# A change to a kernel

A Trainium2 kernel in raw Bass. Each change is traced through the code before it is run; then its result is given, and at the end why.

## The inputs

From the reference program:

~~~python
D_MODEL = 1024
BATCH = 1
SEQ = 512
DEPTH = 1
N_META = 16
EPS = 1e-6
DA_HEADS = 4
DA_HEAD_DIM = 64
DA_V_DIM = 2 * DA_HEAD_DIM
DA_WIDTH = DA_HEADS * DA_V_DIM
ROPE_THETA = 500000.0
ROPE_DIM = DA_HEAD_DIM // 4
Q_BLOCK = 128
GLA_HEADS = 4
GLA_DK = 64
GLA_DV = 128
GLA_WIDTH = GLA_HEADS * GLA_DV
GLA_GATE_RANK = 16
GLA_TAU = 16.0
GLA_CHUNK = 64
MIX_WIDTH = DA_WIDTH + GLA_WIDTH
IN_SIZES = (DA_HEADS * 2 * DA_HEAD_DIM, DA_HEADS * 2 * DA_HEAD_DIM, DA_WIDTH, GLA_HEADS * GLA_DK, GLA_HEADS * GLA_DK, GLA_WIDTH, GLA_WIDTH, GLA_GATE_RANK, GLA_GATE_RANK)
IN_WIDTH = sum(IN_SIZES)
PEER_HEADS = 8
PEER_NKEYS = 128
PEER_EXPERTS = PEER_NKEYS * PEER_NKEYS
PEER_KEY_DIM = 128
PEER_TOPK = 16
PEER_BLOCK = 256
POOL_WINDOWS = (2, 4, 8, 16)
POOL_GROUPS = len(POOL_WINDOWS)
POOL_WIDTH = D_MODEL
POOL_GROUP = POOL_WIDTH // POOL_GROUPS
SGU_CHUNK = 128
SGU_WIDTH = D_MODEL
SGU_HEADS = 8
SGU_HEAD_DIM = SGU_WIDTH // SGU_HEADS
N_BRANCHES = 2
D_FF = 2816
CONV_WIDTH = 3
def setup_inputs(seed=0):
    out = dict(first_inputs(seed))
    for name, value in second_inputs(seed + 1).items():
        if name != "x":
            out[name + "_2"] = value
    return out
def setup_inputs(seed=0):
    import zlib
    import numpy as np
    out = dict(_drawn_inputs(seed))
    spreads = {}
    factors = {'da_subln_w': 9.078,
     'gla_gate_b_f': 2.71,
     'gla_gate_b_b': 2.886,
     'gla_norm_w': 12.014,
     'final_norm_w': 7.257,
     'pool_scale_2': 8.485,
     'sgu_norm_2': 30.489,
     'b_spatial_2': 10.177,
     'conv_b_2': 4.41,
     'ple_norm_2': 200.0,
     'ln2_w': 12.604,
     'ffn_norm_2': 3.987}
    for name, (base, spread) in spreads.items():
        noise = np.random.default_rng([zlib.crc32(name.encode()), seed]).standard_normal(out[name].shape)
        drawn = base * np.exp(spread * noise) if base else spread * noise
        out[name] = jnp.asarray(drawn.astype(out[name].dtype))
    for name, factor in factors.items():
        out[name] = (out[name] * factor).astype(out[name].dtype)
    return out
~~~

## The kernel

This version passes the check below. Parts that the changes do not touch are left out, as marked.

~~~python
from contextlib import ExitStack
import concourse.bass as bass
import numpy as np
from concourse import mybir
P = 128
D = 1024
KC = D // P
T = 512
TT = T // P
M = 16
TM = T + M
HEADS = 4
DH = 64
# ... lines 14 to 26 left out
GS = 16.0
ISW = 1.0 / WS
# ... lines 29 to 48 left out
for _name, _n in (("ln1", 8), ("ln2", 8), ("final1", 8), ("mixn", 8), ("pscale", 8), ("sgun", 8), ("ffnn", 8),
                  ("plen", 8), ("final2", 8), ("convw", 6 * FC), ("convb", 2 * FC), ("subln", 1), ("glan", 1),
# ... lines 51 to 53 left out
NVEC = _at
# ... lines 55 to 91 left out
def build(nc, io, out):
# ... lines 93 to 95 left out
    with ctx:
        def sem(name):
            return ctx.enter_context(nc.semaphore(name))
        WORDS = 53200
        arena = ctx.enter_context(nc.sbuf_tensor("arena", [P, WORDS], f32))
        psum = ctx.enter_context(nc.psum_tensor("psum", [P, 8 * 512], f32))
        class Region:
            def __init__(self, start):
                self.at = self.top = start
            def take(self, n, dt=f32):
# ... lines 106 to 109 left out
                return v if dt is f32 else v.bitcast(dt)
        def v3(ap, a):
            return ap.rearrange("p (a b) -> p a b", a=a)
        def bank(b, n=512, off=0):
            return psum[:, b * 512 + off:b * 512 + off + n]
# ... lines 115 to 127 left out
        vec = base.take(NVEC)
# ... lines 129 to 140 left out
        X = v3(base.take(KC * TM), KC)
# ... lines 142 to 173 left out
        E = v3(Region(x_parts + HEADS * TM // 2).take(2 * T), 2)
        r = Region(first_end)
        E = [E[:, 0, :], E[:, 1, :], r.take(T)]
# ... lines 177 to 212 left out
        own_tok = psum[:, 6 * 512:8 * 512]
# ... lines 214 to 265 left out
        prw = v3(r.take(2 * T), 2)
# ... lines 267 to 269 left out
        pgs = v3(r.take(KC * T), KC)
        yout = v3(r.take(KC * T), KC)
# ... lines 272 to 304 left out
        inv_done, spread_done = sem("inv_done"), sem("spread_done")
        xn_done, xh_done, xl_done = sem("xn_done"), sem("xh_done"), sem("xl_done")
        squares_added = sem("squares_added")
        NORMS = ("ln1", "ln2", "mixn", "ffnn", "plen", "final2")
        ADDED = {"ln1": (3, 7), "ln2": (0, 5), "ffnn": (0, 5), "final2": (0, 5)}
        def roots_table(i):
            nc.scalar.activation(small[:, 48 + i:49 + i], EPSC, ACT.Sqrt)
        class Norm:
            def __init__(self, name, b, sums=None):
                self.i = NORMS.index(name)
                self.b, self.sums = b, b if sums is None else sums
                self.w, self.meta, self.double = VEC[name], name == "ln1", name == "mixn"
                self.cut = name != "final2"
                self.cols = TM if self.meta else T
                self.tiles = TT + 1 if self.meta else TT
                self.n = 2 * TT if self.double else self.tiles
                self.lo, self.hi = ADDED.get(name, (KC, KC))
                self.before = sum(ADDED[x][1] - ADDED[x][0] for x in NORMS[:self.i] if x in ADDED)
                self.sq = nsq1 if self.meta else nsq
                self.squares = xsq if self.double else self.sq
                self.std = (nstd1 if self.meta else nstd)[:, 0:self.n]
                self.inv = (ninv1 if self.meta else ninv)[:, 0:self.n]
# ... lines 327 to 333 stand in the diff
                    act.wait_ge(std_done, self.i + 1)
                    nc.scalar.activation(self.inv, self.std, ACT.Sqrt).then_inc(inv_done, 1)
                else:
                    act.wait_ge(ss_done, self.i + 1)
                    nc.scalar.activation(self.std, bank(self.sums, self.n), ACT.Sqrt, bias=EPSC,
                                         scale=1.0 / D).then_inc(std_done, 1)
                meanwhile()
                if self.cut:
                    for c in range(KC):
                        act.wait_ge(xn_done, self.i * KC + c + 1)
                        nc.scalar.activation(xh[:, c, 0:self.cols], self.sq[:, c, 0:self.cols],
                                             ACT.Copy).then_inc(xh_done, 1)
            def sum(self, pe, c):
                first = c == 0
# ... lines 348 to 361 left out
                    last.then_inc(ss_done, 1)
            def add_squares(self, eng, op):
                for c in range(self.lo + 1, self.hi + 1):
                    eng.wait_ge(sq_act, self.i * KC + c + 1)
                    if c > self.lo + 1:
                        eng.wait_ge(squares_added, self.before + c - self.lo - 1)
                    op.tensor_tensor(self.sq[:, self.lo, 0:self.cols], self.sq[:, self.lo, 0:self.cols],
                                     self.sq[:, c, 0:self.cols], ALU.add).then_inc(squares_added, 1)
            def spread(self, pe):
                pe.wait_ge(inv_done, self.i + 1)
                for at, b in ((TT, self.b), (0, self.b - 1)) if self.double else ((0, self.b),):
                    for t in range(self.tiles):
                        rows = P if t < TT else M
                        last = nc.tensor.matmul(psum[:, b * 512 + t * P:b * 512 + t * P + rows],
                                                self.inv[0:rows, at + t:at + t + 1].to_broadcast([rows, P]),
                                                ident[0:rows, 0:rows], start=True, stop=True)
                    last.then_inc(spread_done, 1)
            def dve(self, dve, dst=None, done=None, meanwhile=lambda: None):
                if self.double:
                    dve.wait_ge(ss_done, self.i + 1)
                    s1, s2 = (bank(self.sums, self.n)[:, j:self.n:2] for j in range(2))
                    dchain.link(nc.vector.tensor_scalar(moments[:, 0:TT], s1, EPS, None, ALU.add))
                    dchain.link(nc.vector.scalar_tensor_tensor(out=moments[:, TT:2 * TT], in0=moments[:, 0:TT], scalar=EPS,
                                                               in1=s2, op0=ALU.mult, op1=ALU.add))
                    nc.vector.reciprocal(self.std, moments).then_inc(std_done, 1)
                else:
                    dve.wait_ge(std_done, self.i + 1)
                    nc.vector.reciprocal(self.inv, self.std).then_inc(inv_done, 1)
# ... lines 390 to 396 stand in the diff
                        nc.vector.scalar_tensor_tensor(
# ... lines 398 to 404 stand in the diff
            def wait_cut(self, pe, c=KC - 1):
                pe.wait_ge(xl_done, self.i * KC + c + 1)
        EPSC = small[:, 0:1]
        NLAM = small[:, 1:2]
        SUBW = small[:, 2:3]
        LAMP = small[:, 4:6]
        LAME = small[:, 6:8]
        nmx = small[:, 8:12]
        zs = small[:, 12:16]
        rzs = small[:, 16:24]
        vss = small[:, 24:32]
        vrs = small[:, 32:40]
        PSC = small[:, 56:64]
        one = ones[:, 0:1]
# ... lines 419 to 421 left out
        def cut_high(act, g, s):
            act.wait_ge(slab_in[s], g * 16 + 16)
            wait(act, slab_done, g * SLOTS + (s + 1 - SLOTS))
            nc.scalar.activation(wh[:, s, :], wraw[:, s, :], ACT.Copy, scale=WS).then_inc(high_cut, 1)
        def cut_high_scaled(act, g, s):
            act.wait_ge(slab_in[s], g * 16 + 16)
            wait(act, slab_done, g * SLOTS + (s + 1 - SLOTS))
            nc.scalar.activation(wh[:, s, :], wraw[:, s, :], ACT.Copy, scale=WS).then_inc(slab_read, 1)
            act.wait_ge(slab_read, g * SLOTS + (s + 1 - LOW_POOL))
            nc.scalar.activation(wraw[:, s, :], wraw[:, s, :], ACT.Copy, scale=WS).then_inc(high_cut, 1)
# ... lines 432 to 438 left out
        class Cuts:
            def __init__(self, eng, cut):
                self.eng, self.cut, self.n = eng, cut, 0
            def upto(self, n):
                while self.n <= min(n, N_END - 1):
                    self.cut(self.eng, self.n // SLOTS, slot(self.n))
                    self.n += 1
            def ahead(self, g, s):
                s += SLOTS - 1
                self.cut(self.eng, g + s // SLOTS, s % SLOTS)
# ... lines 449 to 465 left out
        def chunk(pe, n, sl, ps, sh=None, slo=None, kc=KC, meta=None, norm=None, half=None, cols=T):
            sh = xh if sh is None else sh
            slo = xl if slo is None else slo
            pe.wait_ge(low_cut, n + 1)
            for c in range(kc) if half is None else range(half * kc // 2, (half + 1) * kc // 2):
                if norm is not None:
# ... lines 472 to 474 left out
                if meta is not None:
                    last = parts(meta, *a, sh[:, c, T:TM], slo[:, c, T:TM], c == 0, c == kc - 1)
# ... lines 477 to 522 left out
        act_in = [sem(f"act_in{i}") for i in range(GRP)]
        g_stored, g_in = [sem(f"g_stored{i}") for i in range(2)], [sem(f"g_in{i}") for i in range(2)]
        gelu_out, gated_out, a_cut, expert_done, acc_out = (sem("gelu_out"), sem("gated_out"), sem("a_cut"),
                                                       sem("expert_done"), sem("acc_out"))
        own_turned, own_acted = sem("own_turned"), sem("own_acted")
        own_in = [sem(f"own_in{i}") for i in range(ROWS)]
        own_dotted, own_added = sem("own_dotted"), sem("own_added")
        a_high = sem("a_high")
        final1_out = sem("final1_out")
        pads, small_in = sem("pads"), sem("small_in")
        psc_out, window_out, y_out_, y_high = sem("psc_out"), sem("window_out"), sem("y_out_"), sem("y_high")
        WIN_STEPS = [sum((KC - 1 - i) // 2 + 1 for i in range(p)) for p in range(KC + 1)]
        zpool_out, pool_cut, y_cut = sem("zpool_out"), sem("pool_cut"), sem("y_cut")
        v_out, vsq_out, v_normed = sem("v_out"), sem("vsq_out"), sem("v_normed")
# ... lines 537 to 545 stand in the diff
        def pairs(x, odd):
            at = T if odd else P
            return A_at[x].rearrange("p (a b) -> p a b", a=2)[:, :, at:at + P]
        def expo(n, rows=P):
            b = 6 + n % 2 if n >= 2 else 1 + 2 * n
            return psum[0:rows, b * 512:(b + 1) * 512]
        def need_level_free(eng, h, li):
            if li <= NS:
                eng.wait_ge(lev_done, (h - 1) * len(UNITS) + UNITS.index(li) + 1)
            else:
                eng.wait_ge(wide_done, h)
        def opposite(first, second, s, side):
            n = T // (2 * s)
            gap = second.offset - first.offset + (s if side == 0 else -s)
# ... lines 560 to 562 left out
        def _(sp):
            sp.dma_start(X[:, :, T:TM], io["metaT"]).then_inc(meta_in, 16)
            for i in range(XL):
                c = slice(i * KC // XL, (i + 1) * KC // XL)
                sp.dma_start(X[:, c, 0:T], io["xT"][:, c, :]).then_inc(x_in[i], 16)
                if i == 0:
                    sp.dma_start(pick, io["pick"]).then_inc(picks_in, 16)
                    sp.dma_start(ident, io["ident"]).then_inc(picks_in, 16)
            sp.dma_start(vec, io["vec"]).then_inc(vecs_in, 16)
            for s in range(SLOTS):
                sp.dma_start(wraw[:, s, :], io["w"][s]).then_inc(slab_in[s], 16)
            for dst, name in ((ones, "ones"), (iota, "iota"), (perm, "perm"), (masks, "masks"), (ropec, "ropec"),
                              (ropes, "ropes"), (icnt, "icnt"), (io16, "io16"), (w2[0:DH], "w2"), (wz, "wz"),
                              (steps, "steps"), (strip8, "strip8")):
                sp.dma_start(dst, io[name]).then_inc(consts_in, 16)
            def slabs(lo, hi):
                with sp.Fori(lo // SLOTS, hi // SLOTS) as g:
                    for s in range(SLOTS):
                        sp.wait_ge(low_cut, g * SLOTS + (s + 1 - SLOTS))
                        sp.dma_start(wraw[:, s, :], io["w"][bass.ds(g * SLOTS + s, 1)].rearrange(
                            "a p n -> p (a n)")).then_inc(slab_in[s], 16)
            slabs(SLOTS, N_WO)
            for s in range(SLOTS):
                sp.wait_ge(lev_done, (HEADS - 1) * len(UNITS) + 1 + max(UNITS.index(2 * s), UNITS.index(2 * s + 1)))
                sp.dma_start(wraw[:, s, :], io["w"][N_WO + s]).then_inc(slab_in[s], 16)
            slabs(N_WO + SLOTS, N_PQ + SLOTS)
            sp.wait_ge(res_out, KC)
            sp.dma_start(keysT, io["keysT"]).then_inc(keys_in, 16)
            slabs(N_PQ + SLOTS, N_U + TAIL_AT // SLOTS * SLOTS + 2 * SLOTS)
            sp.wait_ge(g_done, GT * OCT * 2)
            for s in range(SLOTS):
                n = N_U + TAIL_AT // SLOTS * SLOTS + 2 * SLOTS + s
                sp.wait_ge(low_cut, n + 1 - SLOTS)
                sp.dma_start(wraw[:, s, :], io["w"][n]).then_inc(slab_in[s], 16)
            for s in range(GRP):
                sp.dma_start(vraw[:, s, :], io["v"][NK - GRP + s]).then_inc(vslab_in[s], 16)
            sp.wait_ge(g_stored[0], (GD + 1) // 2 * 16)
            sp.wait_ge(g_stored[1], GD // 2 * 16)
            def load_group(g, par, first=False):
                wait(sp, gated_out, (g - 1) * GRP)
                at = NK - GRP if first else (g - 1) * GRP
                sp.dma_start(GB[par], gmat[:, :, bass.ds(at * NT, GRP * NT)].rearrange(
# ... lines 605 to 607 left out
                for s in range(GRP):
                    sp.wait_ge(vlow_cut, g * GRP + (s + 1 - GRP))
                    sp.dma_start(vraw[:, s, :], io["v"][bass.ds(at + s, 1)].rearrange(
                        "a p n -> p (a n)")).then_inc(vslab_in[s], 16)
                    if not isinstance(g, int) or g > 1:
                        sp.wait_ge(gated_out, g * GRP + (s + 1 - GRP))
                    sp.wait_ge(act_stored[s], (g - 1) * 16 + 16)
                    sp.dma_start(act_s[:, s, :], early[bass.ds(at + s, 1)].rearrange(
                        "a p n -> p (a n)")).then_inc(act_in[s], 16)
            load_group(0, 0, first=True)
            load_group(1, 1)
            with sp.Fori(0, GROUPS // 2 - 2) as o:
                load_group(o * 2 + 2, 0)
                load_group(o * 2 + 3, 1)
            load_group(GROUPS - 2, 0)
            slabs(N_POOL, N_POOL + SLOTS)
            load_group(GROUPS - 1, 1)
            sp.wait_ge(acc_out, KC)
            sp.dma_start(wsT, io["wsT"]).then_inc(small_in, 16)
# ... lines 627 to 636 stand in the diff
        def _(pe):
            pe.wait_ge(picks_in, 32)
            n1 = Norm("ln1", 6)
            for c in range(KC):
                n1.sum(pe, c)
            pe.wait_ge(lam_step, 1)
            nc.tensor.matmul(bank(2, 2), pick[0:DH, TT:TT + 1].to_broadcast([DH, P]), LAMP[0:DH, :], start=True,
                             stop=True).then_inc(lam_step, 1)
            n1.spread(pe)
            def rope_swap(n):
                if n == 0:
                    pe.wait_ge(consts_in, 192)
                pe.wait_ge(rope_in, n + 1)
                src = q[:, n, :] if n < HEADS else k[:, n - HEADS, 0:T]
# ... lines 651 to 656 left out
            for n in range(N_Q, N_V):
# ... lines 658 to 661 left out
                elif n > N_Q + 1:
                    if n == N_Q + 2:
                        pe.wait_ge(lam_step, 3)
                    chunk(pe, n, slot(n), bank(n % 4), meta=bank(4 + n % 2, M) if n >= N_K else None)
# ... lines 666 to 668 left out
            for part in range(2):
# ... lines 670 to 673 left out
                for g in range(4):
                    n = N_V + 4 * part + g
                    pe.wait_ge(low_cut, n + 1)
                    for c in range(2):
                        w_h, w_l = wslab(slot(n), c, 512)
                        for t in range(5):
# ... lines 680 to 683 left out
                            last = parts(psum[0:P if t < TT else M, b * 512:(b + 1) * 512],
# ... lines 685 to 689 left out
            for c in range(KC):
                a = wzh[:, c, :], wzl[:, c, :]
                parts(psum[0:DH, 2 * 512:3 * 512], *a, xh[:, c, 0:T], xl[:, c, 0:T], c == 0, c == KC - 1)
                last = parts(psum[0:DH, 3 * 512:3 * 512 + M], *a, xh[:, c, T:TM], xl[:, c, T:TM], c == 0,
# ... lines 694 to 696 left out
            for n in range(N_GQ, N_GR):
# ... lines 698 to 700 left out
                chunk(pe, n, slot(n), bank((0, 1, 2, 1)[i]), meta=bank(0, M, (i - 2) * M) if n >= N_GK else None)
                if i == 0:
                    pe.wait_ge(z_out, 3)
                    for t in (TT, *range(TT)):
                        rows, cols = (P, slice(t * P, (t + 1) * P)) if t < TT else (M, slice(T, TM))
                        b = 4 + t if t < TT else 3
                        nc.tensor.matmul(psum[0:rows, b * 512:(b + 1) * 512], z32[0:DH, cols],
                                         w2[0:DH].rearrange("p h d -> p (h d)"), start=True,
                                         stop=True).then_inc(gate_mm, 1)
            def scores(turn):
                h, t = divmod(turn, TT)
                for c in range(2):
# ... lines 713 to 718 left out
                    nc.tensor.matmul(psum[:, at - half:at], a, k[rows, h, 0:half], start=True, stop=True)
                    nc.tensor.matmul(psum[:, at:at + half], a, k[rows, h, half:TM], start=True,
                                     stop=True).then_inc(score_done, 1)
            def turn_over(turn):
# ... lines 723 to 732 left out
                nc.tensor.transpose(psum[0:M, 6 * 512 + par * P:6 * 512 + (par + 1) * P],
# ... lines 734 to 831 left out
            for h in range(HEADS):
# ... lines 833 to 876 left out
                nc.tensor.matmul(psum[0:M, 2 * 512:3 * 512], KTm[0:DH, h, :], QTm[0:DH, :], start=True,
# ... lines 878 to 885 left out
            n2 = Norm("ln2", 3)
# ... lines 887 to 972 left out
            n4 = Norm("mixn", 7, sums=0)
# ... lines 974 to 1068 left out
            n5 = Norm("ffnn", 7)
# ... lines 1070 to 1105 left out
            n6 = Norm("plen", 0)
            for c in range(KC):
                n6.sum(pe, c)
            pe.wait_ge(p_cut, 2)
# ... lines 1110 to 1120 left out
            n7 = Norm("final2", 0)
            for n in range(N_PG, N_END):
# ... lines 1123 to 1130 left out
                if i:
                    n7.sum(pe, i - 1)
            n7.sum(pe, KC - 1)
            n7.spread(pe)
        @block.scalar
        def _(act):
# ... lines 1137 to 1139 left out
            n1 = Norm("ln1", 6)
# ... lines 1141 to 1149 left out
            for n in range(N_Q, N_V):
                cuts.upto(n + 3)
                act.wait_ge(slab_done, n + 1)
                if n < N_K:
                    nc.scalar.activation(q[:, n, :], bank(n % 4), ACT.Copy, scale=ISW / 8).then_inc(rope_in, 1)
                else:
                    nc.scalar.activation(k[:, n - N_K, T:TM], bank(4 + n % 2, M), ACT.Copy, scale=ISW)
                    nc.scalar.activation(k[:, n - N_K, 0:T], bank(n % 4), ACT.Copy, scale=ISW).then_inc(rope_in, 1)
            act.wait_ge(consts_in, 192)
            nc.scalar.activation(wzh.rearrange("p a b -> p (a b)"), wz, ACT.Copy, scale=WS).then_inc(wz_cut, 1)
            for part in range(2):
                cuts.upto(N_V + 4 * part + 7)
                act.wait_ge(slab_done, N_V + 4 * part + 4)
                dst = (dv, gv)[part]
                for t in range(5):
                    rows = P if t < TT else M
                    b = value_bank(part, t)
                    nc.scalar.activation(dst[0:rows, t, :], psum[0:rows, b * 512:(b + 1) * 512], ACT.Copy,
                                         scale=ISW).then_inc(values_out, 1)
            act.wait_ge(z_done, 1)
            act.wait_ge(pool_step, 2)
            nc.scalar.activation(z32[0:M, 0:T], psum[0:M, 2 * 512:3 * 512], ACT.Copy, scale=ISW).then_inc(z_out, 1)
            nc.scalar.activation(z32[32:32 + M, 1:T], psum[32:32 + M, 2 * 512:3 * 512 - 1], ACT.Copy,
                                 scale=ISW).then_inc(z_out, 1)
            nc.scalar.activation(z32[0:M, T:TM], psum[0:M, 3 * 512:3 * 512 + M], ACT.Copy,
                                 scale=ISW).then_inc(z_out, 1)
            def gated_out_of(n):
                cuts.upto(n + 3)
                act.wait_ge(slab_done, n + 1)
                for c in range(2):
                    rows = slice(DH * c, DH * (c + 1))
                    for half in range(2):
                        d = slice(DH * half, DH * (half + 1))
                        if n < N_GK:
                            last = nc.scalar.activation(gq[d, 2 * (n - N_GQ) + c, :], bank(n - N_GQ)[rows], ACT.Copy,
                                                        scale=ISW / 8)
                        else:
                            last = nc.scalar.activation(gk[d, 2 * (n - N_GK) + c, 0:T], bank(2 - (n - N_GK))[rows],
                                                        ACT.Copy, scale=ISW)
                return last
            def gate_tile(t):
                return (P, bank(4 + t)) if t < TT else (M, psum[0:M, 3 * 512:4 * 512])
# ... lines 1192 to 1198 left out
            for t in tiles_in:
                rows, _ = gate_tile(t)
                chain.link(nc.scalar.activation(gtmp[0:rows, t, :], gtmp[0:rows, t, :], ACT.Exp, scale=-1.0))
# ... lines 1202 to 1206 left out
            for i, t in enumerate(tiles_in):
                rows, _ = gate_tile(t)
                act.wait_ge(gate_out, i + 1)
                nc.scalar.activation(gTh[0:rows, t, :], gT[0:rows, t, :], ACT.Copy, scale=GS).then_inc(gate_act, 1)
            gated_out_of(N_GK + 1)
            for h in range(HEADS):
                for half in range(2):
                    last = nc.scalar.activation(gk[DH * half:DH * (half + 1), h, T:TM],
                                                bank(0, M, h // 2 * M)[DH * (h % 2):DH * (h % 2 + 1)], ACT.Copy,
                                                scale=ISW)
            last.then_inc(proj_out, 1)
            def turn_exp(turn):
                for c in range(2):
# ... lines 1220 to 1223 left out
                    nc.scalar.activation(pr[:, u % 4, :], psum[:, (2 * c + 1) * 512 - TM // 2:(2 * c + 1) * 512 + TM // 2], ACT.Exp,
# ... lines 1225 to 1227 left out
            for n in range(N_GR, N_WO):
                act.wait_ge(slab_done, n + 1)
                nc.scalar.activation(sgr[:, n - N_GR, :], bank(4 + n - N_GR), ACT.Tanh, scale=ISW / 2).then_inc(sig_out, 1)
                if 1 <= n - N_GR <= 2:
                    turn_exp(n - N_GR - 1)
            def turn_copy(turn):
# ... lines 1234 to 1237 left out
                nc.scalar.activation(aT[:, 0:TT, t * P:(t + 1) * P], v3(bank(4 + par), TT), ACT.Copy)
                nc.scalar.activation(aT[0:M, TT, t * P:(t + 1) * P],
                                     psum[0:M, 6 * 512 + par * P:6 * 512 + (par + 1) * P],
                                     ACT.Copy).then_inc(turn_out, 1)
            def head_out(h):
                act.wait_ge(av_done, TT * (h + 1))
                nc.scalar.activation(otmp[:, h, :], bank(7), ACT.Copy).then_inc(av_out, 1)
# ... lines 1245 to 1251 left out
            def step_exp(n):
                h, li = divmod(n, NSTEP)[0], STEPS[n % NSTEP]
                act.wait_ge(e_in, n + 1)
                if li == META:
                    if h >= 1:
                        act.wait_ge(wide_done, h)
                    dst = Em[0:DH, :]
                else:
# ... lines 1260 to 1262 left out
                    dst = E[u % len(E)]
                nc.scalar.activation(dst, expo(n, DH if li == META else P), ACT.Exp,
                                     scale=1.0 / (16 * GS)).then_inc(e_exp, 1)
# ... lines 1266 to 1269 left out
            nc.scalar.activation(Emm[0:DH, :], bank(2, HEADS * M)[0:DH], ACT.Exp,
                                 scale=1.0 / (16 * GS)).then_inc(em_exp, 1)
# ... lines 1272 to 1276 left out
            def head_roots(k):
                act.wait_ge(oss_done, k + 1)
                nc.scalar.activation(gstd[:, k, :], bank(SUM_BANKS[k], P), ACT.Sqrt, bias=EPSC,
                                     scale=1.0 / P).then_inc(ostd_out, 1)
            act.wait_ge(av_out, HEADS)
            def values_out_(h):
# ... lines 1283 to 1285 left out
                nc.scalar.activation(otmp[:, h, :], bank(3), ACT.Copy).then_inc(gav_out, 1)
            def near_copy(h):
# ... lines 1288 to 1291 left out
                nc.scalar.activation(Adiag[h % 2], v3(bank(4 + u % 2), TT), ACT.Copy).then_inc(lev_copied, 1)
            def pair_copy(h):
# ... lines 1294 to 1296 left out
                for odd in range(2):
                    nc.scalar.activation(pairs(h % 2, odd), src[:, odd::2, :], ACT.Copy).then_inc(lev_copied, 1)
            def wide_copy(h):
                act.wait_ge(wide_done, h + 1)
                for half in range(2):
                    off = T // 2 if half == 0 else 0
                    nc.scalar.activation(A[h % 2][:, 2 * half:2 * half + 2, off:off + 256], v3(bank(half), 2),
                                         ACT.Copy).then_inc(wide_out, 1)
                nc.scalar.activation(Am[h % 2][0:M, :], psum[0:M, 2 * 512:3 * 512], ACT.Copy).then_inc(wide_out, 1)
# ... lines 1306 to 1331 left out
            n2 = Norm("ln2", 3)
# ... lines 1333 to 1337 left out
            def query_out(m, n, side):
                act.wait_ge(slab_done, n + 1)
                wait(act, s_done, m - 1)
                nc.scalar.activation(pq[:, side, :], bank(side), ACT.Copy, scale=ISW).then_inc(pq_out, 1)
            def scores_out(m, head, hp, side):
                act.wait_ge(s_done, m + 1)
                wait(act, head_done, head - 1)
                nc.scalar.activation(s_[hp][:, side, :], bank(2 + side), ACT.Copy).then_inc(s_out, 1)
# ... lines 1346 to 1352 left out
            def early_gelu(e, n, x, b, k, buf=act_p, before=act_p):
# ... lines 1354 to 1358 left out
                nc.scalar.activation(buf[:, x, :], bank(b, ND), ACT.Gelu, scale=ISW).then_inc(gelu_out, 1)
            cuts.cut = cut_high_scaled
# ... lines 1361 to 1380 left out
            for v, b in enumerate(TURN_BANKS):
                act.wait_ge(idx_turned, v + 1)
                nc.scalar.activation(idxT[:, v, :], bank(b), ACT.Copy).then_inc(idxT_out, 1)
            for e in range(WOVEN + GAP, TILES_AT):
                spilled(e)
            cuts.cut = cut_high
            def low_half(e):
# ... lines 1388 to 1390 left out
                for j in range(OCT // 2, OCT):
                    tok = e * OCT + j
                    last = nc.scalar.activation(hot_low[b][:, j // QUAD, :, j % QUAD],
                                                hot_slab[b][:, j // QUAD, :, j % QUAD], ACT.Copy,
                                                scale=idxT[:, 2, tok:tok + 1])
                last.then_inc(low_out, 1)
            low_half(0)
            def tile_turn(t):
                par, e = t % 2, TILES_AT + t * TILE_U
                wait(act, g_stored[par], t // 2 * 16)
                for i in range(OCT):
# ... lines 1402 to 1404 left out
                    for half in range(2):
                        act.wait_ge(g_done, t * (2 * OCT) + (2 * i + half + 1))
                        lo = i * OCT + 4 * half
                        nc.scalar.activation(G[par][:, :, lo:lo + 4],
                                             v3(bank(2 * (i % 2) + half), 4).rearrange("p n i -> p i n"),
                                             ACT.Copy).then_inc(g_out, 1)
# ... lines 1411 to 1418 left out
            def value_high(g, s):
                act.wait_ge(vslab_in[s], g * 16 + 16)
                wait(act, expert_done, g * GRP + (s + 1 - GRP))
                nc.scalar.activation(vh[:, s, :], vraw[:, s, :], ACT.Copy, scale=WS).then_inc(vhigh_cut, 1)
            def gated_high(g, s):
                act.wait_ge(gated_out, g * GRP + (s + 1))
                nc.scalar.activation(Ah[:, s, :], at_s[:, s % 2, :], ACT.Copy).then_inc(a_high, 1)
# ... lines 1426 to 1452 left out
            n4 = Norm("mixn", 7, sums=0)
# ... lines 1454 to 1459 left out
            for n in range(N_POOL, N_SV):
# ... lines 1461 to 1464 left out
                nc.scalar.activation(zp[p % 2][:, 16:16 + T], bank(n % 4), ACT.Copy,
                                     scale=ISW).then_inc(zpool_out, 1)
            def gating_values_out(lo, half):
                cuts.upto(lo + 7)
                act.wait_ge(slab_done, lo + 4)
                for t in range(TT):
                    nc.scalar.activation(V2[:, 2 * t + half, :], bank(4 + t), ACT.Gelu,
                                         scale=ISW).then_inc(v_out, 1)
            gating_values_out(N_SV, 0)
            for n in range(N_WP, N_SV2):
                cuts.upto(n + 3)
                act.wait_ge(slab_done, n + 1)
                for o in range(2):
                    p, c = 2 * (n - N_WP) + o, 2 * (N_SV2 - 1 - n) + o
                    nc.scalar.activation(U2[:, c, :], bank(p % 4), ACT.Copy, scale=PSC[:, c:c + 1]).then_inc(
                        y_out_, 1)
                    act.wait_ge(y_out_, p + 1)
                    nc.scalar.activation(yh[:, c, :], U2[:, c, :], ACT.Copy).then_inc(y_high, 1)
# ... lines 1483 to 1489 left out
            nc.scalar.activation(vrs[:, 0:TT], vss[:, 0:TT], ACT.Sqrt, bias=EPSC,
                                 scale=1.0 / D).then_inc(vsq_out, 1)
            for n in range(N_SU, N_GA):
                cuts.upto(n + 3)
                act.wait_ge(slab_done, n + 1)
                nc.scalar.activation(U2[:, n - N_SU, :], bank(n % 2), ACT.Gelu, scale=ISW).then_inc(u_out, 1)
            act.wait_ge(sgu_cut, KC)
            for n in range(N_GA, N_WO2):
# ... lines 1498 to 1500 left out
                if i % 2 == 0:
                    act.wait_ge(slab_done, n + 1)
                    wait(act, branch_out, b - 1)
                    nc.scalar.activation(gat[:, b % 2, :], bank(n % 4), ACT.Sigmoid,
                                         scale=ISW).then_inc(gsig_out, 1)
            n5 = Norm("ffnn", 7)
# ... lines 1507 to 1512 left out
            def up_turn(i):
                for pair in range(2):
                    for side in range(2):
                        s = 2 * pair + side
                        cuts.ahead(i + N_UP // SLOTS, s)
                        act.wait_ge(slab_done, i * SLOTS + (N_UP + s + 1))
                        wait(act, conv_out, i * SLOTS + (s - 3))
                        nc.scalar.activation(upb[s][:, 2:2 + T], bank(s), ACT.Copy,
                                             scale=ISW).then_inc(up_out, 1)
                    act.wait_ge(conv_out, i * SLOTS + (2 * pair + 1))
                    nc.scalar.activation(cv[:, 3 * pair + 2, :], cv[:, 3 * pair, :],
                                         ACT.Gelu).then_inc(cgelu_out, 1)
            up_turn(0)
            with act.Fori(1, FC // 2) as i:
                up_turn(i)
            cuts.n += 2 * FC
            cuts.upto(N_DN + 6)
            with act.Fori(1, FC // SLOTS) as i:
# ... lines 1531 to 1537 stand in the diff
            for c in range(KC):
                act.wait_ge(down_out, c + 1)
                n6.square(c)
            def product_out(c):
                if c % 4 == 3:
                    act.wait_ge(slab_done, N_PP + c // 4 + 1)
                else:
                    act.wait_ge(ple_done, c - c // 4 + 1)
                nc.scalar.activation(yout[:, c, :], bank(c + 1 if c < KC - 1 else 1), ACT.Copy, scale=ISW).then_inc(pple_out, 1)
            cuts.upto(N_PG + 1)
            n6.act(act, lambda: [product_out(c) for c in range(3)])
            cuts.upto(N_PG + 2)
            for c in range(3, KC):
                product_out(c)
                if c == 4:
                    cuts.upto(N_PG + 3)
            n7 = Norm("final2", 0)
            for n in range(N_PG, N_END):
                cuts.upto(n + 3)
                c = n - N_PG
# ... lines 1558 to 1563 stand in the diff
            roots_table(n7.i)
# ... lines 1565 to 1570 stand in the diff
            cuts = Cuts(dve, cut_low)
            dve.wait_ge(vecs_in, 16)
            L = VEC["lam"]
            nc.vector.tensor_tensor(LAMP[0:DH, :], vec[0:DH, L:L + 4:2], vec[0:DH, L + 1:L + 4:2],
                                    ALU.mult).then_inc(lam_step, 1)
            f1, m1 = (vec[:, VEC[n]:VEC[n] + KC] for n in ("final1", "mixn"))
            dchain.link(nc.vector.memset(wpick, 0.0))
            nc.vector.memset(wpick[:, :, 6:7], 1.0 / D)
            nc.vector.scalar_tensor_tensor(out=wpick[:, :, 7], in0=f1, scalar=1.0 / D, in1=f1, op0=ALU.mult,
                                           op1=ALU.mult)
            nc.vector.tensor_tensor(w12, f1, m1, ALU.mult)
            n1 = Norm("ln1", 6)
            n1.add_squares(dve, nc.vector)
            dve.wait_ge(meta_in, 16)
# ... lines 1585 to 1587 left out
            n1.dve(dve, meanwhile=lambda: cuts.upto(2))
# ... lines 1589 to 1591 left out
            nc.vector.tensor_scalar(SUBW, vec[:, VEC["subln"]:VEC["subln"] + 1], 1.0 - LAM_INIT, None, ALU.mult)
            dve.wait_ge(consts_in, 192)
            def rope(n):
                dve.wait_ge(rope_out, n + 1)
                if n < HEADS:
                    dst, m = q[:, n, :], None
                else:
                    dst, m = k[:, n - HEADS, 0:T], k[:, n - HEADS, T:TM]
                a = nc.vector.tensor_tensor(rtmp[:, 0, :], bank(6), ropes[:, 0:T], ALU.mult)
                if m is not None:
                    a = nc.vector.tensor_tensor(rtmp[:, 1, 0:M], bank(7, M), ropes[:, T:TM], ALU.mult)
                a.then_inc(rope_mul, 1)
                a = nc.vector.tensor_tensor(dst, dst, ropec[:, 0:T], ALU.mult)
                if m is not None:
# ... lines 1606 to 1608 left out
                a = nc.vector.tensor_tensor(dst, dst, rtmp[:, 0, :], ALU.add)
                if m is not None:
# ... lines 1611 to 1622 left out
            for i, t in enumerate((TT, *range(TT))):
                rows, x = (P, bank(4 + t)) if t < TT else (M, psum[0:M, 3 * 512:4 * 512])
# ... lines 1625 to 1645 left out
            def scores_max(turn):
                for c in range(2):
                    u = 2 * turn + c
                    dve.wait_ge(score_done, u + 1)
                    nc.vector.tensor_reduce(nmx[:, u % 4:u % 4 + 1], psum[:, (2 * c + 1) * 512 - TM // 2:(2 * c + 1) * 512 + TM // 2],
                                            AX.X, ALU.max, negate=True).then_inc(max_done, 1)
# ... lines 1652 to 1735 left out
            for h in range(HEADS):
                head_norm(1, vec[:, VEC["glan"]:VEC["glan"] + 1], h)
            for n in range(N_WO, N_PQ):
# ... lines 1739 to 1741 left out
                nc.vector.scalar_tensor_tensor(out=X[:, c, 0:T], in0=bank(4 + n % 4), scalar=ISW,
                                               in1=X[:, c, 0:T], op0=ALU.mult,
                                               op1=ALU.add).then_inc(res_out, 1)
            Norm("ln2", 3).dve(dve)
# ... lines 1746 to 1754 left out
            def choose(head, sc, own):
# ... lines 1756 to 1798 left out
                settled(nc.vector.tensor_reduce(gsum[:, 0:TT], g3, AX.X, ALU.add))
# ... lines 1800 to 1803 left out
                for side in range(2):
                    last = nc.vector.tensor_reduce(tiles(idx_tok[:, side, :])[:, :, cols], sel4(side), AX.X, ALU.add)
# ... lines 1806 to 1813 left out
            def own_dots(lo, n):
                dve.wait_ge(own_turned, 1)
                for k in range(lo, lo + n):
# ... lines 1817 to 1819 left out
                    nc.vector.tensor_tensor_reduce(out=x, in0=x, in1=own_tok, scale=1.0, scalar=0.0, op0=ALU.mult,
# ... lines 1821 to 1936 left out
            for c in range(KC):
                dve.wait_ge(own_turned, c + 2)
                nc.vector.scalar_tensor_tensor(out=X[:, c, 0:T], in0=bank(c), scalar=ISW, in1=X[:, c, 0:T],
                                               op0=ALU.mult, op1=ALU.add).then_inc(acc_out, 1)
            n4 = Norm("mixn", 7, sums=0)
            n4.dve(dve)
            nc.vector.tensor_scalar(PSC, vec[:, VEC["pscale"]:VEC["pscale"] + KC], ISW, None,
                                    ALU.mult).then_inc(psc_out, 1)
            def cut_onto(src, h_, l_, done):
                dchain.link(nc.vector.tensor_copy(h_, src))
                nc.vector.tensor_tensor(l_, src, h_, ALU.subtract).then_inc(done, 1)
            for n in range(N_POOL, N_SV):
                p, c = n - N_POOL, N_SV - 1 - n
                cuts.upto(n + 3)
                if n == N_POOL:
                    dve.wait_ge(spread_done, n4.i + 2)
                    for cc in range(KC):
                        nc.vector.scalar_tensor_tensor(out=X[:, cc, 0:T], in0=X[:, cc, 0:T], scalar=f1[:, cc:cc + 1],
# ... lines 1955 to 1978 left out
            dve.wait_ge(small_in, 32)
            for n in range(N_SU, N_GA):
# ... lines 1981 to 1984 left out
                col = vec[:, VEC["sgun"] + h:VEC["sgun"] + h + 1]
# ... lines 1986 to 1993 left out
            for n in range(N_GA, N_WO2):
# ... lines 1995 to 1997 left out
                if i % 2:
                    dve.wait_ge(slab_done, n + 1)
                    dve.wait_ge(gsig_out, b + 1)
                    dst = V2[:, c, :] if b < KC else mtmp[:, b % 2, :]
                    nc.vector.scalar_tensor_tensor(out=dst, in0=bank(n % 4), scalar=ISW, in1=gat[:, b % 2, :],
# ... lines 2003 to 2007 left out
            for n in range(N_WO2, N_UP):
# ... lines 2009 to 2011 left out
                nc.vector.scalar_tensor_tensor(out=X[:, c, 0:T], in0=bank(n % 4), scalar=ISW,
                                               in1=X[:, c, 0:T], op0=ALU.mult,
                                               op1=ALU.add).then_inc(res2_out, 1)
            Norm("ffnn", 7).dve(dve)
            def conv(i, f, pair, side):
                s = 2 * pair + side
                dst = cv[:, 3 * pair + side, :]
                cw = lambda tap: vec[:, bass.ds(f + (VEC["convw"] + tap * 2 * FC + side * FC), 1)]
                cb = vec[:, bass.ds(f + (VEC["convb"] + side * FC), 1)]
                dve.wait_ge(up_out, i * SLOTS + (s + 1))
                dchain.link(nc.vector.tensor_scalar(dst, upb[s][:, 2:2 + T], cw(2), cb, ALU.mult, ALU.add))
                dchain.link(nc.vector.scalar_tensor_tensor(out=dst, in0=upb[s][:, 1:1 + T], scalar=cw(1), in1=dst,
                                                           op0=ALU.mult, op1=ALU.add))
                return nc.vector.scalar_tensor_tensor(out=dst, in0=upb[s][:, 0:T], scalar=cw(0), in1=dst,
# ... lines 2026 to 2054 left out
            dve.wait_ge(p_cut, 1)
            nc.vector.tensor_tensor(ptl, prw, pth, ALU.subtract).then_inc(p_cut, 1)
            cuts.upto(N_PP + 2)
            dve.wait_ge(slab_done, N_PP)
            for c in range(KC):
                nc.vector.scalar_tensor_tensor(out=X[:, c, 0:T], in0=bank(c), scalar=ISW,
                                               in1=X[:, c, 0:T], op0=ALU.mult,
                                               op1=ALU.add).then_inc(down_out, 1)
            cuts.upto(N_PG + 1)
            Norm("plen", 0).dve(dve)
            for n in range(N_PG, N_END):
                cuts.upto(n + 3)
                c = n - N_PG
                dve.wait_ge(pple_out, c + 1)
                dve.wait_ge(psig_out, c + 1)
                dchain.link(nc.vector.tensor_tensor(ptmp[:, c % 2, :], yout[:, c, :], pgs[:, c, :], ALU.mult))
                nc.vector.tensor_tensor(X[:, c, 0:T], X[:, c, 0:T], ptmp[:, c % 2, :],
                                        ALU.add).then_inc(ple_out, 1)
            Norm("final2", 0).dve(dve, dst=yout, done=y_out)
        @block.gpsimd
        def _(pool):
            nc.gpsimd.memset(EPSC, EPS).then_inc(pool_step, 1)
            nc.gpsimd.memset(z32[0:DH], 1.0).then_inc(pool_step, 1)
            pool.wait_ge(wz_cut, 2)
            nc.gpsimd.memset(rtmp, 0.0)
            pool.wait_ge(low_cut, N_WO)
            nc.gpsimd.memset(kt8, 0.0)
            for n in range(N_GR, N_WO):
                pool.wait_ge(slab_done, n + 1)
                for part in range(2):
                    at = part * SLOTS * D // 2 + slot(n) * D // 2
                    last = nc.gpsimd.memset(qt8[:, at:at + D // 2], 0.0)
            last.then_inc(pool_step, 1)
            pool.wait_ge(pool_step, 3)
            Norm("ln2", 3).add_squares(pool, nc.gpsimd)
            pool.wait_ge(low_cut, LOW_POOL)
            def own_fetch(k):
# ... lines 2092 to 2098 left out
                table = io["urows"] if k < PICKS else io["v"].rearrange("a p n -> (a p) n")
# ... lines 2100 to 2124 left out
            for p in range(KC):
# ... lines 2126 to 2132 left out
                for kk in range(c // 2 + 1):
                    w, n = 2 ** kk, WIN_STEPS[p] + kk
                    lo, dst = 2 * w - 1, win[p % 2][kk % 2]
                    if kk:
                        pool.wait_ge(window_out, n)
                    nc.gpsimd.tensor_tensor(dst[:, lo:16 + T], src[:, lo:16 + T], src[:, lo - w:16 + T - w],
                                            ALU.add).then_inc(window_out, 1)
                    src = dst
            pool.wait_ge(small_in, 32)
            w3 = v3(wsT, 8)
            nc.gpsimd.affine_select(out=w3, in_=w3, compare_op=ALU.is_ge, fill=0.0, base=0,
                                    pattern=[[0, 8], [1, P]], channel_multiplier=-1).then_inc(pool_step, 1)
            Norm("ffnn", 7).add_squares(pool, nc.gpsimd)
            pool.wait_ge(res2_out, KC)
# ... lines 2147 to 2152 stand in the diff
    ang = (pos[:, None] * inv[None, :].astype(np.float32)).astype(np.float32)
    ropec, ropes = np.ones((P, TM), np.float32), np.zeros((P, TM), np.float32)
    perm = np.zeros((P, P), np.float32)
    for c in range(2):
        for i in range(ROPE):
            a, b = DH * c + i, DH * c + ROPE + i
            ropec[a] = ropec[b] = np.cos(ang[:, i])
            ropes[a], ropes[b] = -np.sin(ang[:, i]), np.sin(ang[:, i])
            perm[a, b] = perm[b, a] = 1.0
    i = np.arange(P)
    masks = np.zeros((P, len(SMALL) + 1, P), np.uint32)
    masks[:, 0] = np.eye(P, dtype=np.uint32)
    for n, s in enumerate(SMALL):
        masks[:, n + 1] = (i[:, None] // (2 * s) == i[None] // (2 * s)) & (i[:, None] // s != i[None] // s)
# ... lines 2167 to 2169 left out
        before = (i[:, None] > i[None]) & (i[:, None] <= first[None])
# ... lines 2171 to 2181 left out
def layout(a):
# ... lines 2183 to 2191 left out
    cut = np.split(wi, np.cumsum([512, 512, 512, 256, 256, 512, 512, 16])[:].tolist(), axis=1)
    dq, dk, dvw, gqw, gkw, gvw, grw, zf, zb = cut
# ... lines 2194 to 2223 left out
    out = {
        "xT": fm(f["x"][0]), "metaT": fm(f["meta_tokens"]), "vec": np.concatenate(vecs, 1), "w": w,
# ... lines 2226 to 2229 left out
        "pT": fm(f["p_2"][0, 0]), **tables(),
    }
    return {n: np.ascontiguousarray(v) for n, v in out.items()}
def kernel(**inputs):
# ... lines 2234 to 2237 left out
    io = {n: nc.dram_tensor(f"in_{n}", v.shape, mybir.dt.from_np(v.dtype), kind="ExternalInput").ap()
          for n, v in arrays.items()}
    out = nc.dram_tensor("out", (P, KC, T), mybir.dt.float32, kind="ExternalOutput").ap()
    build(nc, io, out)
# ... lines 2242 to 2244 left out
~~~

## The check

Each version is built for the chip and then run in the instruction-level simulator with its race detector on. The run must end, and the outputs must be finite and agree with the reference within bounds. A version can fail by a data race, a semaphore race, a deadlock, NaN or inf, wrong values, a read of memory that it has not written, or a refusal by the build. The simulator fills memory that was never written with NaN and refuses most reads of bytes that still belong to an earlier tile.

## Change 1, to the kernel above

~~~diff
--- before.py
+++ after.py
@@ -327,7 +327,7 @@
             def square(self, c):
                 nc.scalar.activation(self.squares[:, c, 0:self.cols], X[:, c, 0:self.cols],
                                      ACT.Square).then_inc(sq_act, 1)
-                if c == KC - 2 and self.i < len(NORMS) - 1:
+                if c == KC - (1 if self.meta else 2) and self.i < len(NORMS) - 1:
                     roots_table(self.i)
             def act(self, act, meanwhile=lambda: None):
                 if self.double:
@@ -390,7 +390,7 @@
                 meanwhile()
                 dve.wait_ge(spread_done, self.i + 1 + (self.i > NORMS.index("mixn")))
                 inv = psum[:, self.b * 512:self.b * 512 + self.cols]
-                for c in range(KC + 1):
+                for c in range(KC + 1) if dst is None else range(SHARED, KC):
                     if c < KC:
                         o = dst[:, c, 0:T] if dst is not None else self.sq[:, c, 0:self.cols]
                         w = w12[:, c:c + 1] if self.double else vec[:, self.w + c:self.w + c + 1]
@@ -398,7 +398,7 @@
                             out=o, in0=X[:, c, 0:self.cols], scalar=w,
                             in1=inv, op0=ALU.mult,
                             op1=ALU.mult).then_inc(xn_done if self.cut else done, 1)
-                    if c and self.cut:
+                    if self.cut and c:
                         dve.wait_ge(xh_done, self.i * KC + c)
                         nc.vector.tensor_tensor(xl[:, c - 1, 0:self.cols], self.sq[:, c - 1, 0:self.cols],
                                                 xh[:, c - 1, 0:self.cols], ALU.subtract).then_inc(xl_done, 1)
@@ -537,9 +537,11 @@
         u_out, mix_done, mix_read, sgu_cut = sem("u_out"), sem("mix_done"), sem("mix_read"), sem("sgu_cut")
         gsig_out, branch_out, m_cut, res2_out = (sem("gsig_out"), sem("branch_out"), sem("m_cut"),
                                                  sem("res2_out"))
+        y_shared, SHARED = sem("y_shared"), 3
+        yinv = pgs[:, 0, :]
         up_out, conv_out, cgelu_out, ffn_cut = (sem("up_out"), sem("conv_out"),
                                                            sem("cgelu_out"), sem("ffn_cut"))
-        down_out, p_in, p_cut = sem("down_out"), sem("p_in"), sem("p_cut")
+        down_out, p_cut = sem("down_out"), sem("p_cut")
         pple_out = sem("pple_out")
         psig_out, ple_done, ple_out, y_out, stored = (sem("psig_out"), sem("ple_done"), sem("ple_out"),
                                                       sem("y_out"), sem("stored"))
@@ -627,10 +629,13 @@
             sp.dma_start(bsp, io["bsp"].partition_broadcast(P)).then_inc(small_in, 16)
             slabs(N_POOL + SLOTS, N_UP + SLOTS)
             sp.wait_ge(res2_out, KC)
-            sp.dma_start(prw, io["pT"]).then_inc(p_in, 16)
+            sp.dma_start(prw, io["pT"]).then_inc(small_in, 16)
             slabs(N_UP + SLOTS, N_END)
-            for c in range(KC):
-                sp.wait_ge(y_out, c + 1)
+            for c in (SHARED, 0, SHARED + 1, SHARED + 2, 1, SHARED + 3, 2, *range(SHARED + 4, KC)):
+                if c < SHARED:
+                    sp.wait_ge(y_shared, SHARED + 2 + c)
+                else:
+                    sp.wait_ge(y_out, c - SHARED + 1)
                 sp.dma_start(out[:, c, :], yout[:, c, :]).then_inc(stored, 16)
             sp.wait_ge(stored, 16 * KC)
         @block.tensor
@@ -1531,7 +1536,7 @@
                 for s in range(SLOTS):
                     cuts.ahead(i + N_DN // SLOTS, s)
             cuts.n += (FC // SLOTS - 1) * SLOTS
-            act.wait_ge(p_in, 16)
+            act.wait_ge(small_in, 48)
             nc.scalar.activation(pth, prw, ACT.Copy).then_inc(p_cut, 1)
             cuts.upto(N_PP + 2)
             n6 = Norm("plen", 0)
@@ -1558,6 +1563,9 @@
                 if c:
                     act.wait_ge(ple_out, c)
                     n7.square(c - 1)
+                    if c <= SHARED:
+                        nc.scalar.activation(yout[:, c - 1, :], X[:, c - 1, 0:T], ACT.Copy,
+                                             scale=vec[:, n7.w + c - 1:n7.w + c]).then_inc(y_shared, 1)
                 act.wait_ge(slab_done, n + 1)
                 nc.scalar.activation(pgs[:, c, :], bank(2 + c % 4), ACT.Sigmoid,
                                      scale=ISW).then_inc(psig_out, 1)
@@ -1565,6 +1573,8 @@
             act.wait_ge(ple_out, KC)
             n7.square(KC - 1)
             n7.act(act)
+            act.wait_ge(spread_done, len(NORMS) + 1)
+            nc.scalar.activation(yinv, psum[:, n7.b * 512:n7.b * 512 + T], ACT.Copy).then_inc(y_shared, 1)
         @block.vector
         def _(dve):
             dchain.eng = dve
@@ -2147,6 +2157,9 @@
             for z in upb:
                 nc.gpsimd.memset(z[:, 0:2], 0.0).then_inc(pads, 1)
             Norm("final2", 0).add_squares(pool, nc.gpsimd)
+            pool.wait_ge(y_shared, SHARED + 1)
+            for c in range(SHARED):
+                nc.gpsimd.tensor_tensor(yout[:, c, :], yout[:, c, :], yinv, ALU.mult).then_inc(y_shared, 1)
 def tables():
     inv = np.power(np.float32(500000.0), -np.arange(0, 2 * ROPE, 2, dtype=np.float32) / np.float32(2 * ROPE))
     pos = np.concatenate([np.arange(M, TM), np.arange(M)]).astype(np.float32)
~~~

### Trace

1. Hunks in order.
- `square`: the `roots_table` call moves from c=6 to c=7 for ln1 only.
- `dve`: with a `dst` the loop covers c=3..7; the condition is reordered.
- Declarations: adds `y_shared`, `SHARED=3`, `yinv=pgs[:, 0, :]`; drops `p_in`.
- SP: the `prw` load now increments `small_in`; stores follow a new order on two semaphores.
- ACT: waits `small_in` 48 instead of `p_in`.
- ACT final loop: writes yout[0..2] as X times a weight column.
- ACT tail: copies PSUM bank 0 into `yinv`.
- Pool tail: multiplies yout[0..2] by `yinv`.

2. Does ln1 still prepare its root table legally? `roots_table(0)` writes small[:,48] from EPSC. `KC - 1` is 7, the last square. Norms 1..4 keep c=6; final2 (i=5) is excluded by `self.i < len(NORMS) - 1` and keeps its explicit call. The write moves one ACT instruction later and carries no semaphore, so no count changes.

3. Which callers have a `dst`? Only `Norm("final2", 0).dve(dve, dst=yout, done=y_out)` among printed calls. There `cut` is false, so the xh/xl branch never runs. Trips are c=3,4,5,6,7, giving `y_out` 1..5. Other norms keep c=0..8, and `self.cut and c` has the same truth value. `SHARED` is a local of `build`, assigned before the engine blocks call the method, so the closure resolves.

4. Can the merged `small_in` meet a wait wrongly? The increments shown are `wsT` (16), `bsp` (32), `prw` (48). DVE waits 32 before the N_SU loop. The third DMA is issued only after `sp.wait_ge(res2_out, KC)`, and those eight increments come from DVE after its wait for 32. So both earlier DMAs have delivered their full 16 before `prw` starts. Pool's wait for 32 might execute late, but `prw` cannot replace either missing increment, since 32 has already been reached. ACT's 48 needs all three complete, so `prw` has landed before `pth`. DVE's read of `prw` waits `p_cut` 1, which follows ACT. No printed line still names `p_in`; left-out lines cannot be checked.

5. New ACT writes, first trip c=1: `act.wait_ge(ple_out, 1)`, square(0), then yout[0] = X[0]*w. Who last used yout[0]? ACT wrote it in `product_out(0)`; DVE read it into ptmp[0]. That multiply goes through `dchain.link`, and the following add increments `ple_out` to 1. The add also finishes X[0]. Both the old read and the new input are therefore closed. Middle trip c=2 handles yout[1] behind `ple_out` 2; last, c=3, handles yout[2] behind `ple_out` 3. For c=4..7 nothing extra happens. `y_shared` becomes 1, 2, 3.

6. Is the weight operand valid? `vec[:, n7.w+c-1:n7.w+c]` is [128,1] fp32 in SBUF. DVE waits `vecs_in` 16 before its first work, and ACT is behind DVE's `ple_out`, so the load is ordered transitively. DVE read the same final2 columns in the old form. A pointer scale on an ACTIVATE is legal, by the Trainium skill's ScalarE page.

7. Could yout[0..2] overlay the squares being added by Pool? They are live when ACT copies all of n6's `nsq` to `xh`: `product_out(0..2)` runs in n6's `meanwhile`, before those copies, and DVE consumes the values only after n6's DVE loop. The two ranges must be distinct for the values of both to survive. `yout` and `pgs` are separate `r.take` results.

8. `yinv` overwrites pgs[0]. The sigmoid for c=0 wrote it; DVE consumed it before `ple_out` 1. ACT has waited `ple_out` 8 before the last square, well before the copy, so this is closed.

9. Is 7 the right spread count? ln1, ln2, mixn, ffnn, plen and final2 give 1+1+2+1+1+1 = 7. ACT waits `len(NORMS)+1` = 7; DVE waits 5+1+1 = 7. PE issues four spread matmuls with the increment on the last, and matmuls complete in order by the TensorE page. The copy covers all 512 columns written by t=0..3. ACT has already issued the std activation, DVE answers with `inv_done`, PE spreads; ACT waits only afterwards, so there is no cycle.

10. Who else touches bank 0 now? After the same spread count, ACT reads psum[:,0:512] for `yinv` while DVE reads it five times. Nothing orders these reads. The bytes overlap without a writer, so an overlap test sees read against read. The Trainium skill's PSUM page is stricter: ScalarE and VectorE reads of the same bank and quadrant together raise `PSUM_COLLISION`. On the chip this is a real hazard. Whether the check flags two reads is not printed.

11. A related layout bears on that question. The M-row turn transposes go to `6 * 512 + par * P`, two alternating slots in one bank, and `turn_copy` reads one by `par`. That layout suggests overlap by bytes rather than bank exclusion, but the PE waits are left out, so it is only an indication. Step 10 remains an open risk.

12. Pool: `y_shared` is 3 from the loop plus 1 from the copy, so `wait_ge(y_shared, 4)` needs all four ACT completions. Trips c=0,1,2 multiply in place to reach 5, 6, 7. Operands are SBUF fp32 [128,512], legal for GpSimd; no PSUM operand occurs. Each core reads its own partitions. DVE writes only yout[3..7], so there is no overlap. Pool's preceding `add_squares` ends before the norm's sum can finish, so reaching this wait is possible.

13. Stores: the tuple expands to 3,0,4,5,1,6,2,7. Waits are `y_out` 1; `y_shared` 5; `y_out` 2, 3; `y_shared` 6; `y_out` 4; `y_shared` 7; `y_out` 5. Every chunk appears once, and `stored` ends at 128. ACT increments cannot meet 5, since they total four and Pool begins after them.

14. Values: the former operation was (X*w)*inv in fp32. ACT forms X*w, Pool multiplies by a copied inv. The factors agree and X is no longer modified after `ple_out`. Agreement stays within rounding.

15. Weighing: ordering, counts, lifetimes and operand rules close. The riskiest access is ACT's bank 0 copy beside DVE's reads: its data are closed by `act.wait_ge(spread_done, len(NORMS) + 1)`, its collision with the other reader is not. If anything fails first, it should be a reported PSUM bank conflict. Since both accesses are reads and the values are stable, the forecast is a pass with that reservation.

Verdict before the run: it passes the check (chance of passing: 70 in 100).

### Result

The version failed with a data race.

~~~text
PsumBankConflict: PSUM bank conflict (core 0): Activation READ(psum) and the earlier DVE READ(psum) both use PSUM bank 0, partitions 0-31, and nothing orders them: the earlier instruction is DVE instruction #2703 and engine Activation is only synchronized with DVE instructions through #2698.
Prior Instruction I-17655 : DVE TensorScalarPtr out=[dt.float32@arena_set+28159:[[53200, 128], [1, 512]]] in=[dt.float32@arena_set+19951:[[53200, 128], [1, 512]], dt.float32@arena_set+3048:[[53200, 128], [1, 1]], dt.float32@psum_set:[[4096, 128], [1, 512]]] op0=AluOpType.mult reverse0=False op1=AluOpType.mult reverse1=False apply_transpose=False is_tensor_scalar_addr=False is_scalar_tensor_tensor=True is_tensor_tensor_scan=False negate_second_output=False  update:S[y_out]++1
Current Instruction I-14112 : ACT Activation wait:S[spread_done]>=7 out=[dt.float32@arena_set+20479:[[53200, 128], [1, 512]]] in=[dt.float32@psum_set:[[4096, 128], [1, 512]], 0, 1, 0] func=ActivationFunctionType.Copy  update:S[y_shared]++1
~~~

## Trying a fix

Step 10 names it: Activation's `yinv` copy shares bank 0 with DVE's reads through #2703, while ACT is synchronized only through #2698. DVE must wait for that copy; making ACT wait for `y_out` would put Pool's share behind all five DVE products.

~~~diff
--- before.py
+++ after.py
@@ -390,4 +390,6 @@
                 meanwhile()
                 dve.wait_ge(spread_done, self.i + 1 + (self.i > NORMS.index("mixn")))
+                if dst is not None:
+                    dve.wait_ge(y_shared, SHARED + 1)
                 inv = psum[:, self.b * 512:self.b * 512 + self.cols]
                 for c in range(KC + 1) if dst is None else range(SHARED, KC):
~~~

DVE's five bank 0 reads now follow ACT's copy. There is no cycle: the copy needs `spread_done` 7, whose reciprocal DVE issues before the new wait. ACT supplies all four counted `y_shared` increments, and Pool's later three follow those. The other norms have no `dst`. The remaining risk is a second fault in the merged `small_in` count or the `yout` lifetimes, both of which the trace closes. Chance of passing: 90 in 100.

The patched version passed the check.

The run confirms that the wait closes the reported conflict and that no second fault shows in the check; the patched version was not run on a chip. It cures the fault: the two readers now take turns on bank 0. It gives up the overlap of the `yinv` copy with DVE's first products, while Pool's multiplies may still run beside DVE's. The wait's other three counts add no order, since ACT issues the scaled copies before that copy.

## Why change 1 failed

The deciding rule is in the message and on the Trainium skill's PSUM page: two engines on one bank and quadrant at the same time collide, reads against reads included. Before the change, DVE was the bank's sole reader after the final2 spread, so its wait for PE was enough. A chip would be harmed when the reads coincide: the page measured error 1004 and mostly wrong data for colliding reads.

The trace in hindsight. Step 10 found the exact pair and the exact rule, then left it open: "Whether the check flags two reads is not printed." The check fails a version for a data race, and the PSUM page counts reads against reads as a collision. Together these made a failure by data race the better forecast.

Step 11 weakened the finding with a guess from `6 * 512 + par * P`, whose waits it had not seen; two slots in one bank say nothing about unordered access. Step 15 then let stable values outweigh the collision, although the page says colliding reads return wrong data. Its claim that "ordering" closes contradicts step 10, which had found that nothing orders these reads. Step 9 rightly found no cycle and the count 7, but that wait orders ACT after PE, and not against DVE's reads that follow the same spread.

Step 7 holds: `n7.square` writes the same `nsq` that n6 uses, so ranges that must be distinct in n6 are distinct in the final loop too. Step 4 holds as well: `prw` is loaded after DVE's wait for 32. The patched version passed with both places unchanged.

To carry over. When a change gives a second engine a read of a PSUM bank, look for an order between the two readers, by a direct wait or a chain of waits through other engines; a shared wait on the producer does not order them, and unordered reads of one bank and quadrant by two engines can collide.
